# A change to a kernel

A Trainium2 kernel in raw Bass. Each change is traced through the code before it is run; then its result is given, and at the end why.

## The inputs

From the reference program:

~~~python
D_MODEL = 2048
BATCH = 1
SEQ = 256
DEPTH = 2
DEC_BATCH = 8
DEC_SEQ = 4
PAST_LEN = 1024
PAGE_SIZE = 128
NORM_EPS = 1e-6
NEG_INF = -1e30
MIX_WIDTH = D_MODEL
D_CONV = MIX_WIDTH // 2
CONV_WIDTH = 31
GLA_HEADS = 4
GLA_DV = MIX_WIDTH // 2
GLA_DK = GLA_DV // 2
GLA_HK = GLA_DK // GLA_HEADS
GLA_HV = GLA_DV // GLA_HEADS
GLA_RANK = 16
GLA_GATE_NORM = 16.0
GLA_CHUNK = 64
D_SGU = MIX_WIDTH // 2
SGU_GROUPS = 4
SGU_GD = D_SGU // SGU_GROUPS
SGU_CHUNK = 128
ATT_HD = 64
ATT_HEADS = (MIX_WIDTH // 2) // ATT_HD
ATT_KV_HEADS = 2
ATT_REP = ATT_HEADS // ATT_KV_HEADS
ATT_WIDTH = ATT_HEADS * ATT_HD
KV_WIDTH = ATT_KV_HEADS * ATT_HD
WINDOW = 128
D_FF = ((8 * D_MODEL + 3 * 256 - 1) // (3 * 256)) * 256
IN_AB = 2 * D_CONV + 2 * GLA_DK + 2 * GLA_DV + GLA_RANK
IN_CD = 2 * D_SGU + ATT_WIDTH + 2 * KV_WIDTH
kernel_name = 'hybrid_conv_gla_sgu_swa_step'
_drawn_inputs = setup_inputs
def setup_inputs(seed: int = 0) -> dict:
    key = jax.random.key(seed)
    ks = iter(jax.random.split(key, 40))
    d = D_MODEL
    wb = min(WINDOW, PAST_LEN)
    def nrm(shape, s):
        return jax.random.normal(next(ks), shape, jnp.float32) * s
    return {
        'x_prompt': nrm((BATCH, SEQ, d), 1.0),
        'x_sample': nrm((DEC_BATCH, DEC_SEQ, d), 1.0),
        'c_prompt': nrm((BATCH, d), 1.0),
        'c_sample': nrm((DEC_BATCH, d), 1.0),
        'state_conv': nrm((DEC_BATCH, CONV_WIDTH - 1, D_CONV), 0.5),
        'state_gla': nrm((DEC_BATCH, GLA_HEADS, GLA_HK, GLA_HV), 1.0),
        'cache_k': nrm((DEC_BATCH, wb, ATT_KV_HEADS, ATT_HD), 1.0),
        'cache_v': nrm((DEC_BATCH, wb, ATT_KV_HEADS, ATT_HD), 1.0),
        'w_ada': nrm((DEPTH, d, 6 * d), 0.5 * d ** -0.5),
        'b_ada': nrm((DEPTH, 6 * d), 0.02),
        'g_mix': 1.0 + nrm((DEPTH, d), 0.05),
        'g_ffn': 1.0 + nrm((DEPTH, d), 0.05),
        'w_in_ab': nrm((d, IN_AB), d ** -0.5),
        'conv_w': nrm((CONV_WIDTH, D_CONV), CONV_WIDTH ** -0.5),
        'conv_b': nrm((D_CONV,), 0.02),
        'conv_ln_g': 1.0 + nrm((D_CONV,), 0.05),
        'conv_ln_b': nrm((D_CONV,), 0.02),
        'gla_w_gate': nrm((GLA_RANK, GLA_DK), GLA_RANK ** -0.5),
        'gla_b_gate': nrm((GLA_DK,), 0.02),
        'gla_g_norm': 1.0 + nrm((GLA_HV,), 0.05),
        'w_in_cd': nrm((d, IN_CD), d ** -0.5),
        'sgu_w': nrm((SGU_GROUPS, SGU_CHUNK, SGU_CHUNK), SGU_CHUNK ** -0.5),
        'sgu_b': 1.0 + nrm((SGU_GROUPS, SGU_CHUNK), 0.05),
        'sgu_ln_g': 1.0 + nrm((D_SGU,), 0.05),
        'sgu_ln_b': nrm((D_SGU,), 0.02),
        'att_sinks': nrm((ATT_HEADS,), 1.0),
        'w_out': nrm((DEPTH, MIX_WIDTH, d), MIX_WIDTH ** -0.5),
        'w_ffn_gate': nrm((DEPTH, d, D_FF), d ** -0.5),
        'w_ffn_up': nrm((DEPTH, d, D_FF), d ** -0.5),
        'w_ffn_down': nrm((DEPTH, D_FF, d), D_FF ** -0.5),
        'g_final': 1.0 + nrm((d,), 0.05),
    }
def setup_inputs(seed=0):
    import zlib
    import numpy as np
    out = dict(_drawn_inputs(seed))
    spreads = {}
    factors = {'g_ffn': 2.784,
     'conv_b': 8.0,
     'conv_ln_g': 6.766,
     'conv_ln_b': 23.521,
     'gla_b_gate': 6.276,
     'gla_g_norm': 7.521,
     'sgu_b': 7.628,
     'sgu_ln_b': 2.85,
     'att_sinks': 3.144}
    for name, (base, spread) in spreads.items():
        noise = np.random.default_rng([zlib.crc32(name.encode()), seed]).standard_normal(out[name].shape)
        drawn = base * np.exp(spread * noise) if base else spread * noise
        out[name] = __import__('jax').numpy.asarray(drawn.astype(out[name].dtype))
    for name, factor in factors.items():
        out[name] = (out[name] * factor).astype(out[name].dtype)
    return out
~~~

## The kernel

This version passes the check below. Parts that the changes do not touch are left out, as marked.

~~~python
from contextlib import ExitStack
import concourse.bass as bass
from concourse import mybir
import numpy as np
F32 = mybir.dt.float32
F32R = mybir.dt.float32r
U32 = mybir.dt.uint32
ALU = mybir.AluOpType
ACT = mybir.ActivationFunctionType
AX = mybir.AxisListType
P = 128
D = 2048
KT = D // P
NP_TOK = 256
NSEQ, TS = 8, 4
T = NP_TOK + NSEQ * TS
# ... lines 17 to 24 left out
HEADS = 4
SLOT = 2 * KT * P
ADA_N = 512
UNITS = 6 * D // ADA_N
# ... lines 29 to 34 stand in the diff
GELU_2C = 2.0 * (2.0 / np.pi) ** 0.5
GELU_K = GELU_2C * 0.044715
NEG = -1e30
# ... lines 38 to 40 left out
for _name, _n in (("g_mix", 2 * KT), ("g_ffn", 2 * KT), ("g_final", KT), ("conv_b", CT), ("conv_ln_g", CT),
                  ("conv_ln_b", CT), ("gla_b_gate", HEADS), ("gla_g_norm", 2), ("sgu_ln_g", CT), ("sgu_ln_b", CT),
# ... lines 43 to 46 left out
class Seg:
    def __init__(self, kind, layer, bodies, m, first, pair0=None, idle=0, group=0):
        self.kind, self.layer, self.bodies, self.m = kind, layer, bodies, m
        self.first = first
        self.pair0, self.idle = pair0, idle
        self.group = group
        self.steps = bodies * m
        self.ktiles = BLK // 2 if kind == "down" else KT
        self.two = kind != "down"
        self.width = 2 * self.ktiles * P
        self.act_links = {"gate": 4, "gu": 4, "sgu": 4}.get(kind, 0)
        self.dve_links = {"gate": TAPS + 1, "zconv": TAPS + 1, "gu": 2, "out": 4,
                          "down": 2 if group else 4}.get(kind, 0)
def plan():
    segs, norm = [], "norm"
    segs += [Seg("gate", 0, 4, 2, 0, 0, 4), Seg("zconv", 0, 4, 2, 8, 4),
             Seg("z", 0, 2, 2, 16, 12, group=16)]
    segs += ["mix0", Seg("out", 0, 4, 2, 0, MIX_PAIRS), norm]
    for layer in range(2):
# ... lines 66 to 77 stand in the diff
SEGS = [s for s in PLAN if isinstance(s, Seg)]
_n = _sig = _gel = _x = 0
_q = KT
for _s in SEGS:
    _s.n0, _s.sig0, _s.gel0, _s.q0, _s.x0 = _n, _sig, _gel, _q, _x
    _n += _s.steps
    if _s.kind in ("gate", "gu"):
        _sig += _s.steps
    if _s.kind == "sgu":
        _sig += _s.steps
        _gel += _s.steps
    if _s.kind == "z":
        _q += CT
    if _s.kind == "out" or _s.kind == "down" and _s.group:
# ... lines 92 to 94 left out
for _a, _b in zip(SEGS, SEGS[1:] + [None]):
    _a.next = _b
_kinds = set()
for _s in SEGS:
    _s.opens = _s.kind not in _kinds and _s.kind in ("gate", "out", "gu")
# ... lines 100 to 106 stand in the diff
        RESTARTS.append(_b.n0)
    if isinstance(_a, Seg):
        _a.norm_next = len(RESTARTS) + 1 if _b == "norm" else None
        _a.mixed_next = _b in ("mix0", "mix1")
        _a.then_wait = _a.kind != "sgu" and (not isinstance(_b, Seg) or _a.kind == "down")
ATT = []
for _i in range(4):
# ... lines 114 to 119 stand in the diff
SQUARES = [0, 16, 24, 40, 56, 72, 88]
PE_SQUARES = [39, 55, 71, 87]
# ... lines 122 to 125 left out
GLA_A = 4 * PRE + 2 * MIX_PAIRS
# ... lines 127 to 130 left out
def taken_by_pe(q):
    return sum(q > last for last in PE_SQUARES)
def lin(i, per, c):
    return c if i is None else i * per + c
class Links:
    def __init__(self, eng, sem):
        self.eng, self.sem, self.n, self.i, self.per = eng, sem, 0, None, 0
    def value(self, n):
        return n if self.i is None else self.i * self.per + n
    def mark(self, ins):
        ins.then_inc(self.sem, 1)
        self.n += 1
        return self.n
    def wait(self, n):
        self.eng.wait_ge(self.sem, self.value(n))
# ... lines 146 to 153 left out
def build(nc, t, o):
    ctx = ExitStack()
    with ctx:
        def sb(name, shape, dt=F32, stack=ctx):
            return stack.enter_context(nc.sbuf_tensor(name, shape, dt))
        sems = {}
        def sem(name):
            if name not in sems:
                sems[name] = ctx.enter_context(nc.semaphore(name))
            return sems[name]
        x = sb("x", [P, KT, T])
        with ExitStack() as a:
            act_hi = sb("act_hi", [P, KT, T], F32R, stack=a)
            act_lo = sb("act_lo", [P, KT, T], F32R, stack=a)
        with ExitStack() as a:
            free_hi = sb("free_hi", [P, KT * T], stack=a)
            free_lo = sb("free_lo", [P, KT * T], stack=a)
        sb("operand", [P, 2 * KT * T])
        raw = sb("raw", [P, 2, SLOT])
        with ExitStack() as a:
            w_hi = sb("w_hi", [P, 2, SLOT // 2], F32R, stack=a)
        with ExitStack() as a:
# ... lines 176 to 191 left out
        with ExitStack() as a:
            aring = sb("aring", [P, 2, 4 * ADA_N], stack=a)
# ... lines 194 to 212 left out
        with ExitStack() as a:
            g_low = sb("g_low", [P, 512], stack=a)
        sb("adarow_home", [P, ADA_N])
# ... lines 216 to 227 left out
        with ExitStack() as a:
            amod = sb("amod", [P, KT, S9], stack=a)
        with ExitStack() as a:
            tile_stats = sb("tile_stats", [P, 3, CT, 6], stack=a)
        sb("amod_home", [P, KT * S9])
        with ExitStack() as a:
# ... lines 234 to 236 left out
            wgate = sb("wgate", [16, HEADS * P], stack=a)
# ... lines 238 to 243 left out
        with ExitStack() as a:
# ... lines 245 to 262 left out
        with ExitStack() as a:
            hid_hi = sb("hid_hi", [P, BLK, T], F32R, stack=a)
            hid_lo = sb("hid_lo", [P, BLK, T], F32R, stack=a)
        with ExitStack() as a:
            sb("under_z20", [P, 20 * T], stack=a)
            taps_prod = sb("taps_prod", [P, TS, NSEQ, TAPS], stack=a)
        with ExitStack() as a:
            tn = sb("tn", [P, 2, 4, T], stack=a)
            hist = sb("hist", [P, CT, NSEQ * HIST], stack=a)
        with ExitStack() as a:
# ... lines 273 to 278 stand in the diff
        sb("region", [P, 51968 // 4])
        ps = ctx.enter_context(nc.psum_tensor("ps", [P, 8, 512], F32))
        SNEW_BANKS = 0, 1, 5, 6
# ... lines 282 to 286 left out
        amod_ready = sem("amod_ready")
        part_done, part_hi, part_split, first_hi = (sem(name) for name in ("part_done", "part_hi", "part_split", "first_hi"))
        rows_set, g_turned, g_ready, w_sums, rows_ready, bias_set = (
            sem(name) for name in ("rows_set", "g_turned", "g_ready", "w_sums", "rows_ready", "bias_set"))
        zv_turned, zv_ready, stats_ready, vn_ready, wr_ready, sguv_turned, turn_set = (
            sem(name) for name in ("zv_turned", "zv_ready", "stats_ready", "vn_ready", "wr_ready", "sguv_turned", "turn_set"))
        sel2_ready = sem("sel2_ready")
# ... lines 294 to 299 stand in the diff
         cache_stored, centred, cond_landed, cond_log, cond_ready, cond_sig, cond_terms, consts_landed,
         conv_affined, conv_log, conv_ready, conv_sig, conv_stored, conv_terms, conv_y, drained, dve_links,
         e_ready, exps, gelu_arg, gelu_sq, gla_rs, gla_y, gla_yy, gsig_log, gsig_ready, gsig_terms,
         gstate_stored, half_done, hi_done, hid_hi_done, hid_ready, history_landed, history_zero, kl_ready,
# ... lines 304 to 310 left out
         x_updated, y_ready, yd_ready) = (
            sem(name) for name in (
                "act_links", "act_ready", "ada_biased", "ada_cols", "ada_rows", "ada_used", "att_ready",
# ... lines 314 to 317 left out
                "half_done", "hi_done", "hid_hi_done", "hid_ready", "history_landed", "history_zero", "kl_ready",
# ... lines 319 to 327 left out
        src = {"gate": t["w_ab"], "zconv": t["w_ab"], "z": t["w_ab"], "kv": t["w_cd"],
               "q": t["w_cd"], "sgu": t["w_cd"], "out": t["w_out"], "gu": t["w_gu"], "down": t["w_dn"]}
        LAYER_STEPS = {"out": KT // 2, "gu": FF_T, "down": 2 * KT}
        def flat(ap):
            return ap.rearrange("p a n -> p (a n)")
        def at(buf, j, lo=0, hi=None):
            hi = buf.shape[-1] if hi is None else hi
# ... lines 335 to 347 left out
                return (sqb[:, 0], sqb[:, 1], sg[:, 0], sg[:, 1])[q % 4]
            return sqb[:, q % 2]
# ... lines 350 to 356 stand in the diff
            return lin(u[0], 1, u[1])
        def steps_of(seg, i, base):
            for j in range(seg.m):
                k = seg.m * base + j
                yield lin(i, seg.m, seg.n0 + k), (seg.n0 + k) % 2, lin(i, seg.m, k)
# ... lines 362 to 383 left out
        def mix_bank(g):
            return (4, 2 * (1 - OUT1.n0 % 2), 6, 4)[g]
        geb_of = [free_lo[:, j * T:(j + 1) * T] for j in (KT - 4, KT - 2)]
        gkl_of = [free_lo[:, j * T:(j + 1) * T] for j in (KT - 3, KT - 1)]
        gb, la_terms_of, la_sum = (free_hi[:, j * T:(j + 1) * T] for j in (KT - 4, KT - 2, KT - 1))
        def pre_slot(s):
            return aring[:, s] if s < 2 else pre_ring[:, s - 2]
        def pair_of(seg, ls):
            if seg.pair0 is None or ls < seg.idle:
                return None
            return seg.pair0 + ls - seg.idle
        def ends_double(seg, ls):
            p = pair_of(seg, ls)
            return p is not None and p % 4 == 3
        def opens_kernel(seg, i, base):
            return seg is SEGS[0] and i is None and base == 0
        block = ctx.enter_context(nc.Block())
        @block.sync
        def _(sp):
            def load_step(seg, n, par, ls):
                rows = src[seg.kind][bass.ds(ls + (seg.first + seg.layer * LAYER_STEPS.get(seg.kind, 0)), 1)]
                rows = rows.rearrange("a p n -> p (a n)")
                w = seg.width // 2
                for h in range(2):
                    if not (isinstance(n, int) and n < 2):
                        sp.wait_ge(split_done, n * 2 + (h - 3))
# ... lines 410 to 418 stand in the diff
                    sp.wait_ge(ada_used, unit_no(u) * 4 + (s - 3))
                rows = t["w_ada"][bass.ds(unit_no(u) * 4 + s, 1)]
                sp.dma_start(pre_slot(s), rows.rearrange("a p n -> p (a n)")).then_inc(cond_w_landed[s], 16)
            def body(seg, i, base, last=False):
                for j, (n, par, ls) in enumerate(steps_of(seg, i, base)):
                    if opens_kernel(seg, i, base) and j == 0:
                        open_layer0()
                    elif j == 0 and base == 0 and i is None and seg.kind == "out":
                        pass
                    elif not (last and j == seg.m - 1):
                        load_step(seg, n + 1, 1 - par, ls + 1)
                    elif seg.next:
# ... lines 431 to 436 stand in the diff
                sp.wait_ge(zr_split, 2)
                load_step(SEGS[0], 1, 1, 1)
                sp.wait_ge(ada_used, 4 * PRE)
# ... lines 440 to 443 left out
            def mix0():
                for h in range(HEADS):
                    if h < 2:
                        sp.wait_ge(ada_used, GLA_A + h - 1)
                    else:
                        sp.wait_ge(state_stored, 16 * (h - 1))
                    sp.dma_start(aring[:, h % 2, :], t["state_glaT"][h]).then_inc(ada_landed[h % 2], 16)
# ... lines 451 to 454 left out
                store_states(HEADS - 1)
                sp.wait_ge(state_stored, 16 * HEADS)
# ... lines 457 to 461 left out
            def store_states(h):
# ... lines 463 to 465 left out
                sp.dma_start(o["gla_s"][h], aring[:, h % 2, :]).then_inc(state_stored, 16)
# ... lines 467 to 489 left out
            for u in range(4, PRE):
                for s in range(4):
                    load_pre((None, u), s)
                if u == 4:
                    load_step(SEGS[0], 0, 0, 0)
            for seg, after in zip(PLAN, PLAN[1:] + [None]):
                if seg in ("mix0", "mix1"):
                    load_step(after, after.n0 + 1, (after.n0 + 1) % 2, 1)
                if seg == "mix0":
                    mix0()
                elif seg == "mix1":
                    mix1()
# ... lines 502 to 507 stand in the diff
                        bj = VEC["sgu_ln_b"]
                        sp.dma_start(mix_a[65:66, :], t["sgu_bT"].rearrange("a g t -> a (g t)")).then_inc(mix1_consts, 16)
# ... lines 510 to 526 left out
            sp.wait_ge(gstate_stored, 16 * HEADS)
# ... lines 528 to 530 left out
        def _(pool):
# ... lines 532 to 536 left out
            def sum_squares(n, q):
                for k in range(n - (q + n - 1 in PE_SQUARES)):
                    pool.wait_ge(sq_ready, q + k + 1)
                    if k == 0:
                        if q:
                            pool.wait_ge(stat_ready, SQUARES.index(q))
# ... lines 543 to 566 left out
        def _(pe):
            sets = [0]
            stats = [0]
            def half(seg, n, par, h, first, hidden=None):
# ... lines 571 to 573 left out
                if in_parts:
                    pe.wait_ge(part_split, RESTARTS.index(n - 1) + 1)
# ... lines 576 to 593 left out
                mm.then_inc(half_done, 1)
# ... lines 595 to 597 left out
            def out_part(n, par, h, kts):
# ... lines 599 to 606 left out
                if kts[0] == 0:
                    mm.then_inc(half_done, 1)
            def att_scores(u):
# ... lines 610 to 614 left out
                if blk == 2:
                    pe.wait_ge(kv_landed, 32)
                    pe.wait_ge(qs_ready, 1)
                    for s in range(4 * r0, 4 * r0 + 4):
                        for g in range(2):
                            gp = slice(64 * g, 64 * g + 64)
                            to = ps[32 * (s % 4):32 * (s % 4) + 32, 4 + g, 0:KEYS]
                            rows = qs[gp, s].rearrange("p r t -> p (r t)")
                            pe.matmul(to[:, 0:P], rows, kcache[gp, s, :], start=True, stop=True)
                            mm = pe.matmul(to[:, P:KEYS], rows, zkv[gp, 0, NP_TOK:T], start=True, stop=True)
                else:
                    pe.wait_ge(drained, Q_SEG.n0 + r0 // 2 + 1)
# ... lines 627 to 655 left out
            def att_values(u):
# ... lines 657 to 663 left out
                if blk == 2:
                    for s in range(4 * r0, 4 * r0 + 4):
                        for g in range(2):
# ... lines 667 to 669 left out
                            rows = to[dims, 32 * (s % 4):32 * (s % 4) + 32]
                            pe.matmul(rows, vcache[:, s, dims], ptp[:, cols], start=True, stop=False)
                            mm = pe.matmul(rows, vnew[:, dims], ptp[0:32, cols_new], start=False, stop=True)
# ... lines 673 to 680 left out
            def att_point(p):
# ... lines 682 to 684 left out
                    att_scores(p)
                if 2 <= p < len(ATT) + 2:
# ... lines 687 to 692 stand in the diff
                gj = VEC["sgu_ln_g"]
                for j in range(CT):
# ... lines 695 to 704 left out
            def turn_values(j):
                pe.wait_ge(drained, SGU_SEG.n0 + j + 1)
# ... lines 707 to 732 left out
            def restart(n, par):
                pe.wait_ge(drained, n - 1)
                for k0, k1 in SETS:
                    pe.wait_ge(act_ready, sets[0] * KT + k1)
                    for h in range(2):
# ... lines 738 to 747 left out
                        if k1 == KT:
                            mm.then_inc(half_done, 1)
            def ada_slot(u, s):
# ... lines 751 to 753 left out
                for j in range(4):
                    mm = pe.matmul(ps[32 * j:32 * j + 32, ADA_BANK, :], cond[:, 4 * s + j, :],
                                   pre_slot(s)[:, j * ADA_N:(j + 1) * ADA_N], start=(s == 0), stop=(s == 3))
                mm.then_inc(ada_used, 1)
            def ada_pair(p):
# ... lines 759 to 772 stand in the diff
            def double_turn(d):
                pe.wait_ge(ada_rows, PRE + d + 1)
                pe.wait_ge(ada_biased, PRE + d)
                if d == 0:
                    pe.wait_ge(sel2_ready, 2)
                for q in range(4):
                    mm = pe.matmul(ps[:, SEL_BANK, 18 * q:18 * q + 18], adarow[:, q * P:(q + 1) * P], sel2[:],
                                   start=True, stop=True)
                mm.then_inc(ada_cols, 1)
            def ada_turn(u):
                pe.wait_ge(ada_rows, unit_no(u) + 1)
                if not first_unit(u):
                    pe.wait_ge(ada_biased, unit_no(u))
# ... lines 786 to 809 left out
            def body(seg, i, base, first=False, hidden=None):
                for j, (n, par, ls) in enumerate(steps_of(seg, i, base)):
                    p = pair_of(seg, ls)
                    if opens_kernel(seg, i, base):
                        if j == 0:
                            continue
                        pe.wait_ge(zr_drained, 1)
                    if first and seg.kind == "out" and seg.layer and j == 0:
                        out_part(n, par, 0, range(CT))
                        out_part(n, par, 1, range(CT))
# ... lines 820 to 828 stand in the diff
                        ada_pair(p)
                    if att_point_of(seg, ls, 0) is not None:
                        att_point(att_point_of(seg, ls, 0))
                    half(seg, n, par, 1, first and j == 0, hidden if j == 0 else None)
# ... lines 833 to 841 left out
                    if att_point_of(seg, ls, 1) is not None:
# ... lines 843 to 845 left out
                    if ends_double(seg, ls):
                        double_turn(p // 4)
            def opening(g):
                tiles_g = range(4 * g, 4 * g + 4)
                def gate_half(h):
# ... lines 851 to 858 left out
                    if g == 3:
                        mm.then_inc(half_done, 1)
# ... lines 861 to 873 left out
            def mix0():
# ... lines 875 to 879 left out
                pe.wait_ge(drained, Z_SEG.n0 + Z_SEG.steps)
                pe.wait_ge(rstd_ready, 2)
                for h in range(HEADS):
# ... lines 883 to 886 left out
                    else:
                        pe.wait_ge(ada_biased, PRE + MIX_PAIRS // 4)
# ... lines 889 to 913 left out
                    pe.wait_ge(ada_landed[h % 2], 16 * (MIX_PAIRS + h // 2 + 1))
# ... lines 915 to 922 left out
                    for c in range(4):
                        rows = slice(64 * (c % 2), 64 * (c % 2) + 64)
# ... lines 925 to 948 left out
                    for r in range(2):
                        for s in range(4):
                            rows = slice(32 * s, 32 * s + 32)
# ... lines 952 to 958 left out
                pe.wait_ge(snew_used, 2 * HEADS)
                pe.wait_ge(gla_y, HEADS)
                pe.wait_ge(gla_rs, HEADS)
            def mix1(after):
# ... lines 963 to 971 left out
                for h in range(2):
                    pe.wait_ge(split_done, after.n0 * 2 + h + 1)
# ... lines 974 to 1033 left out
        def _(act):
            L = Links(act, act_links)
            sums = [0]
            def split(seg, n, par, h):
                act.wait_ge(weights_landed[2 * par + h], (n - par) * 8 + 16)
                if not (isinstance(n, int) and n == 0):
                    act.wait_ge(half_done, n * 2 + (h - 1))
                w = seg.width // 2
                act.activation(w_hi[:, h, 0:w], raw[:, par, h * KT * P:h * KT * P + w], ACT.Copy).then_inc(hi_done, 1)
            def high_part(seg, n, par, h, k0, k1):
                act.wait_ge(weights_landed[2 * par + h], (n - par) * 8 + 16)
                at0 = h * KT * P
                return act.activation(w_hi[:, h, k0 * P:k1 * P], raw[:, par, at0 + k0 * P:at0 + k1 * P], ACT.Copy)
            def split_behind_restart(seg, n, par):
                act.wait_ge(part_done, RESTARTS.index(n - 1) + 1)
                high_part(seg, n, par, 0, 0, EARLY).then_inc(part_hi, 1)
                act.wait_ge(half_done, n * 2 - 1)
# ... lines 1051 to 1065 left out
            def epilogue(seg, n, par, ls, tiles=None):
                b0, b1 = ps[:, 2 * par, 0:T], ps[:, 2 * par + 1, 0:T]
                act.wait_ge(half_done, n * 2 + (1 if tiles == (0,) else 2))
                act.wait_ge(drained, n)
                if seg.kind in ("zconv", "z"):
                    act.activation(at(z, ls * 2 + seg.group), b0, ACT.Copy)
                    act.activation(at(z, ls * 2 + (seg.group + 1)), b1, ACT.Copy).then_inc(drained, 1)
# ... lines 1073 to 1078 left out
                elif seg.kind in ("gate", "gu"):
# ... lines 1080 to 1083 left out
                    if seg.kind == "gu":
                        act.wait_ge(drained, n + 1)
                        act.activation(at(hid_hi, ls + seg.first % BLK), prod[:], ACT.Copy).then_inc(hid_hi_done, 1)
# ... lines 1087 to 1093 left out
                elif seg.kind == "out" or seg.group:
                    for b in range(2 if seg.two else 1):
# ... lines 1096 to 1101 left out
                        act.activation(sqb[:, b if seg.two else (seg.q0 + par + seg.n0) % 2], at(x, j), ACT.Square).then_inc(sq_ready, 1)
                        if seg.layer and seg.group:
                            act.activation(at(x, j), at(x, j), ACT.Copy, scale=flat_at(vec, j + VEC["g_final"])) \
                                .then_inc(x_scaled, 1)
            def ada_copy(u):
                act.wait_ge(ada_used, unit_no(u) * 4 + 4)
# ... lines 1108 to 1110 left out
            def double_copy(d):
                act.wait_ge(ada_used, 4 * PRE + 8 * (d + 1))
                act.wait_ge(ada_cols, PRE + d)
                act.activation(adarow[:], ps[:, ADA_BANK, :], ACT.Copy).then_inc(ada_rows, 1)
# ... lines 1115 to 1142 left out
            def body(seg, i, base, last=False):
                for j, (n, par, ls) in enumerate(steps_of(seg, i, base)):
                    end = last and j == seg.m - 1
                    nxt = seg.next if end else seg
# ... lines 1147 to 1153 left out
                    if nxt and isinstance(n, int) and n in RESTARTS:
# ... lines 1155 to 1159 left out
                    if opens_kernel(seg, i, base) and j == 0:
                        act.wait_ge(zr_done, 1)
# ... lines 1162 to 1167 stand in the diff
                            conv_silu(k)
                    if seg.kind == "z" and ls == 3:
                        for k in range(2, CT // 2 + 1):
                            conv_silu(k)
                    if att_point_of(seg, ls, 0) is not None:
# ... lines 1173 to 1175 left out
                    first_done = end and seg.norm_next and seg.kind == "out"
                    if first_done:
                        epilogue(seg, n, par, ls, (0,))
                    if nxt and end and seg.norm_next:
                        act.wait_ge(half_done, n * 2 + 2)
                        high_part(nxt, n + 1, 1 - par, 1, 0, CT).then_inc(first_hi, 1)
                    if seg.kind == "sgu":
# ... lines 1183 to 1186 left out
                        if att_point_of(seg, ls, 1) is not None:
# ... lines 1188 to 1191 left out
                    if seg.kind == "q" and att_point_of(seg, ls, 1) is not None:
# ... lines 1193 to 1195 left out
                    if nxt and end and seg.norm_next:
# ... lines 1197 to 1204 left out
            def norm_group(k, g):
                layer, part = divmod(k, 2)
                shift = layer * 96 + part * 48
# ... lines 1208 to 1210 left out
                for b in range(k1 - k0):
                    j = k0 + b
# ... lines 1213 to 1218 stand in the diff
                def gate_terms(h):
                    act.wait_ge(la_ready, h + 1)
# ... lines 1221 to 1238 left out
                for h in range(HEADS):
# ... lines 1240 to 1247 left out
                    if h < HEADS - 1:
# ... lines 1249 to 1256 left out
                    if h < HEADS - 1:
# ... lines 1258 to 1260 left out
                act.wait_ge(gstate_stored, 16 * HEADS)
                act.wait_ge(conv_stored, 16 * (CT + 1))
                split(after, after.n0, after.n0 % 2, 1)
# ... lines 1264 to 1291 left out
            def weight_rows():
                act.wait_ge(w_sums, 1)
                rows = mix_a[64:65, :].rearrange("a (g t) -> a g t", t=T)
# ... lines 1295 to 1304 left out
            def mix1(after):
# ... lines 1306 to 1316 left out
                act.wait_ge(half_done, 2 * after.n0)
# ... lines 1318 to 1353 left out
            norms = 1
# ... lines 1355 to 1373 left out
        def _(dve):
# ... lines 1375 to 1380 left out
            def low_part(seg, n, par, h, k0, k1):
                at0 = h * KT * P
                return dve.tensor_tensor(w_lo[:, h, k0 * P:k1 * P], raw[:, par, at0 + k0 * P:at0 + k1 * P],
                                         w_hi[:, h, k0 * P:k1 * P].bitcast(F32), ALU.subtract)
            def split_lo_behind_restart(seg, n, par):
                dve.wait_ge(part_hi, RESTARTS.index(n - 1) + 1)
# ... lines 1387 to 1409 left out
            def first_tile(seg, n, par, ls):
                dve.wait_ge(half_done, n * 2 + 1)
                dve.wait_ge(drained, n)
                resid(seg, ps[:, 2 * par, 0:T], ls * 2, 0, None, x_updated)
            def epilogue(seg, n, par, ls, first_done=False):
# ... lines 1415 to 1417 left out
                dve.wait_ge(half_done, n * 2 + 2)
# ... lines 1419 to 1454 left out
                else:
                    resid(seg, b0, ls, 0, drained, x_updated if seg.group else None)
            def conv(j, taps, marks):
# ... lines 1458 to 1469 left out
                for k in taps:
# ... lines 1471 to 1479 left out
                    if k == 0:
                        marks[0] = L.mark(dve.tensor_scalar(acc, row, wk, flat_at(vec, j + VEC["conv_b"]), ALU.mult, ALU.add))
                        continue
# ... lines 1483 to 1487 left out
            def ada_bias(u):
                dve.wait_ge(ada_cols, unit_no(u) + 1)
                b = bass.ds(unit_no(u) * 4 + VEC["b_ada"], 4)
                dve.tensor_tensor(mods[:, bass.ds(unit_no(u) * 4, 4), :],
                                  ps[:, SEL_BANK, 0:64].rearrange("p (q s) -> p q s", s=16)[:, :, 0:S9],
                                  vec[:, b].unsqueeze(2).to_broadcast([P, 4, S9]), ALU.add).then_inc(ada_biased, 1)
            def double_bias(d):
                dve.wait_ge(ada_cols, PRE + d + 1)
                at0 = DOUBLES[d] * 4
                cols = ps[:, SEL_BANK, 0:72].rearrange("p (q u s) -> p u q s", q=4, s=S9)
                for r in range(2):
                    b = VEC["b_ada"] + at0 + 4 * r
                    ins = dve.tensor_tensor(mods[:, at0 + 4 * r:at0 + 4 * r + 4, :], cols[:, r],
                                            vec[:, b:b + 4].unsqueeze(2).to_broadcast([P, 4, S9]), ALU.add)
                ins.then_inc(ada_biased, 1)
            def body(seg, i, base, last=False):
                marks = [0, 0]
                convolves, opening = seg.kind in ("gate", "zconv"), seg.kind == "gate" and i is None and base == 0
                tile = lin(i, 1, base + (4 if seg.kind == "zconv" else 0))
                for j, (n, par, ls) in enumerate(steps_of(seg, i, base)):
                    end = last and j == seg.m - 1
                    nxt = seg.next if end else seg
                    hurry = end and seg.then_wait
                    if nxt:
                        if isinstance(n, int) and n in RESTARTS:
                            split_lo_behind_restart(nxt, n + 1, 1 - par)
# ... lines 1514 to 1520 stand in the diff
                        if seg.kind == "z" and ls == 2:
                            for k in range(2):
# ... lines 1523 to 1528 left out
                        if att_point_of(seg, ls, 0) is not None:
# ... lines 1530 to 1540 left out
                    if seg.kind == "sgu":
                        if ls:
                            value_stats(ls - 1)
                        if att_point_of(seg, ls, 1) is not None:
                            att_slot(att_point_of(seg, ls, 1))
                    epilogue(seg, n, par, ls, seg.kind == "out" and end)
                    if seg.kind == "q" and att_point_of(seg, ls, 1) is not None:
                        att_slot(att_point_of(seg, ls, 1))
                    if seg is OUT1 and ls_is_first(i, ls):
                        values_out()
                    if nxt and end and seg.norm_next:
                        dve.wait_ge(first_hi, seg.norm_next)
                        low_part(nxt, n + 1, 1 - par, 1, 0, CT)
                        dve.wait_ge(hi_done, n * 2 + 4)
                        low_part(nxt, n + 1, 1 - par, 1, CT, KT).then_inc(split_done, 1)
                    elif nxt and hurry and not seg.mixed_next:
# ... lines 1557 to 1562 stand in the diff
                        conv(tile, range(16), marks)
                    elif convolves:
                        conv(tile, range(8, 16) if j == 0 else range(24, TAPS) if not opening else range(20, TAPS), marks)
            def scales(k, first, last):
                layer, part = divmod(k, 2)
                scale = layer * 96 + part * 48 + KT
                g = VEC["g_ffn" if part else "g_mix"] + KT * layer
                dve.scalar_tensor_tensor(amod[:, first:last, :], mods[:, scale + first:scale + last, :], 1.0,
                                         vec[:, g + first:g + last].unsqueeze(2).to_broadcast([P, last - first, S9]),
                                         ALU.add, ALU.mult).then_inc(amod_ready, (last - first) // 4)
# ... lines 1573 to 1580 left out
            def samples(k, g):
                layer, part = divmod(k, 2)
                shift = layer * 96 + part * 48
# ... lines 1584 to 1626 left out
            def samples_affine():
                gj, bj = VEC["conv_ln_g"], VEC["conv_ln_b"]
                rows = y_all_s
# ... lines 1630 to 1632 left out
                dve.tensor_tensor(rows, rows, b, ALU.add).then_inc(conv_affined, 1)
# ... lines 1634 to 1650 left out
            def mix0(after):
# ... lines 1652 to 1670 left out
                dve.wait_ge(half_done, 2 * (Z_SEG.n0 + Z_SEG.steps))
# ... lines 1672 to 1677 left out
                dve.wait_ge(drained, Z_SEG.n0 + Z_SEG.steps)
# ... lines 1679 to 1682 left out
                for h in range(HEADS):
# ... lines 1684 to 1688 left out
                    for c in range(2):
                        rows = slice(64 * c, 64 * c + 64)
# ... lines 1691 to 1735 left out
                dve.wait_ge(gstate_stored, 16 * HEADS)
# ... lines 1737 to 1809 left out
            def gather_samples():
                dve.wait_ge(drained, Q_SEG.n0 + Q_SEG.steps)
                dve.tensor_copy(qs[:], zq[:, :, NP_TOK:T].rearrange("p r (b t) -> p b r t", t=TS)).then_inc(qs_ready, 1)
            def mix1(after):
# ... lines 1814 to 1827 left out
                def low(g):
                    dve.wait_ge(mixhi_done, CT + HEADS + 2 + g)
# ... lines 1830 to 1832 left out
                dve.wait_ge(mixhi_done, CT + HEADS + 1)
# ... lines 1834 to 1851 left out
            for r in range(2):
                rows = slice(64 * r, 64 * r + 64)
                dve.tensor_copy(sel2[rows, S9 * r:S9 * r + S9], sel[rows]).then_inc(sel2_ready, 1)
# ... lines 1855 to 1865 left out
            for g in range(4):
                ada_bias((None, 4 + g))
                dve.wait_ge(ada_biased, 5 + g)
# ... lines 1869 to 1871 left out
                if g == 0:
                    split_lo(SEGS[0], 0, 0, 0)
                    split_lo(SEGS[0], 0, 0, 1)
                if g < 2:
                    scaled(0, g + 2)
# ... lines 1877 to 1883 stand in the diff
                    norms += 1
                elif seg == "mix0":
# ... lines 1886 to 1888 left out
                else:
                    if seg.kind == "kv":
# ... lines 1891 to 1907 left out
def kernel(**inputs):
# ... lines 1909 to 1917 left out
    f["w_ada"] = a["w_ada"].reshape(2, 4, 4, P, UNITS, ADA_N).transpose(0, 4, 1, 3, 2, 5).reshape(8 * UNITS, P, 4 * ADA_N)
# ... lines 1919 to 1924 left out
    u, v, q, kv = tiles(cd[:, 0:CT * P]), tiles(cd[:, CT * P:q0]), tiles(q), tiles(cd[:, kv0:])
    f["w_cd"] = np.concatenate([paired(kv[0:1], kv[1:2]), paired(q[0::2], q[1::2]), paired(u, v)])
# ... lines 1927 to 1934 left out
    f["state_glaT"] = a["state_gla"].transpose(1, 2, 0, 3).reshape(HEADS, P, NSEQ * 256)
# ... lines 1936 to 1951 left out
    rows = np.arange(P)[:, None, None]
# ... lines 1953 to 1992 left out
~~~

## The check

Each version is built for the chip and then run in the instruction-level simulator with its race detector on. The run must end, and the outputs must be finite and agree with the reference within bounds. A version can fail by a data race, a semaphore race, a deadlock, NaN or inf, wrong values, a read of memory that it has not written, or a refusal by the build. The simulator fills memory that was never written with NaN and refuses most reads of bytes that still belong to an earlier tile.

## Change 1, to the kernel above

~~~diff
--- before.py
+++ after.py
@@ -29,6 +29,8 @@
 PRE = 8
 PAIRS = 80
 MIX_PAIRS = 16
+UNDER_NORM = {1: (24, 25), 2: (77, 78, 79)}
+SIDE_PAIRS = 24, 25, 77, 78
 DOUBLES = [8, 10, 16, 18, 12, 14] + list(range(20, 48, 2))
 KEYS = P + NSEQ * TS
 EPS = 1e-6
@@ -66,12 +68,12 @@
         if layer:
             segs += [Seg("kv", 1, 1, 1, 0), Seg("q", 1, 2, 2, 1), Seg("sgu", 1, 4, 2, 5), "mix1",
                      Seg("out", 1, 4, 2, 0), norm]
-        segs += [Seg("gu", layer, 11, 2, 0, None if layer else 24),
-                 Seg("down", layer, 8, 2, 0, None if layer else 46)]
+        segs += [Seg("gu", layer, 11, 2, 0, None if layer else 26),
+                 Seg("down", layer, 8, 2, 0, None if layer else 48)]
         if layer:
             segs += [Seg("gu", 1, 11, 2, 22)]
         else:
-            segs += [Seg("gu", 0, 9, 2, 22, 62), Seg("gu", 0, 2, 2, 40)]
+            segs += [Seg("gu", 0, 7, 2, 22, 64, 1), Seg("gu", 0, 4, 2, 36)]
         segs += [Seg("down", layer, 8, 2, 16, group=1), norm]
     return segs
 PLAN = plan()
@@ -100,7 +102,8 @@
     _kinds.add(_s.kind)
     _s.unrolled = _s.pair0 is not None or _s.kind in ("q", "sgu")
     _s.peel = _s.bodies - 1 if _s.unrolled else int(_s.bodies == 2 or _s.opens or _s.kind == "out" or
-                                                    _s.kind == "gu" and _s.first == 0)
+                                                    _s.kind == "gu" and _s.first == 0 or
+                                                    _s.kind == "down" and _s.group and not _s.layer)
 RESTARTS = []
 for _a, _b in zip(PLAN, PLAN[1:]):
     if _a == "norm":
@@ -114,6 +117,8 @@
     ATT += [(0, 2 * _i, 2), (1, 2 * _i, 1), (1, 2 * _i + 1, 1)]
 ATT += [(2, 0, 0), (2, 1, 0)]
 Q_SEG = next(s for s in SEGS if s.kind == "q")
+OUT0 = next(s for s in SEGS if s.kind == "out")
+DOWN0 = next(s for s in SEGS if s.kind == "down" and s.group)
 OUT1 = next(s for s in SEGS if s.kind == "out" and s.layer)
 SGU_SEG = next(s for s in SEGS if s.kind == "sgu")
 Z_SEG = next(s for s in SEGS if s.kind == "z")
@@ -273,6 +278,9 @@
             sb("under_tn", [P, 2 * 4 * T], stack=a)
             pre_ring = sb("pre_ring", [P, 2, 4 * ADA_N], stack=a)
         with ExitStack() as a:
+            sb("under_side", [P, 4800], stack=a)
+            side = sb("side", [P, 2, 2, 4 * ADA_N], stack=a)
+        with ExitStack() as a:
             sb("under_uext", [P, 24 * T], stack=a)
             zr_hi = sb("zr_hi", [P, KT * P], F32R, stack=a)
             zr_lo = sb("zr_lo", [P, KT * P], F32R, stack=a)
@@ -294,6 +302,7 @@
         zr_landed, zr_hi_done, zr_split, zr_done, zr_drained = (sem(name) for name in zr_hist)
         weights_landed = [sem(f"weights_landed{i}") for i in range(4)]
         ada_landed = [sem("ada_landed0"), sem("ada_landed1")]
+        side_landed = {p: sem(f"side_landed{p}") for p in SIDE_PAIRS}
         cond_w_landed = [sem(f"cond_w_landed{s}") for s in range(4)]
         y_stored, x_scaled = sem("y_stored"), sem("x_scaled")
         (act_links, act_ready, ada_biased, ada_cols, ada_rows, ada_used, att_ready, att_turned, b_ready,
@@ -350,7 +359,17 @@
         y_all = uext[:, :, 0:NP_TOK]
         y_all_s = uext[:, :, UW:UE].rearrange("p c (b w) -> p c b w", w=SW)[:, :, :, 0:TS]
         def pair_uses(p):
-            return p + 1 + (HEADS // 2 if p >= MIX_PAIRS else 0)
+            return p + 1 - sum(q < p for q in SIDE_PAIRS) + (HEADS // 2 if p >= MIX_PAIRS else 0)
+        def unit_of(p, r):
+            n = 4 * ADA_N
+            if p in UNDER_NORM[1]:
+                return side[:, p - UNDER_NORM[1][0], r]
+            if p in SIDE_PAIRS:
+                at0 = 0 if p == UNDER_NORM[2][0] else KT * T - n
+                return (free_hi, free_lo)[r][:, at0:at0 + n]
+            return aring[:, r, :]
+        def norm_pairs(seg):
+            return UNDER_NORM.get(RESTARTS.index(seg.n0) + 1, ()) if seg.n0 in RESTARTS else ()
         def first_unit(u):
             return u[0] is None and u[1] == 0
         def unit_no(u):
@@ -410,9 +429,13 @@
                     sp.dma_start(raw[:, par, h * KT * P:h * KT * P + w], rows[:, h * w:(h + 1) * w]) \
                         .then_inc(weights_landed[2 * par + h], 16)
             def load_pair(p):
+                before = max((q for q in range(p) if q not in SIDE_PAIRS), default=None)
                 for r in range(2):
-                    sp.wait_ge(ada_used, 4 * PRE + 2 * p - 1 + r if p else 4 * PRE - 3 + r)
                     rows = t["w_ada"][(DOUBLES[p // 4] + r) * 4 + p % 4]
+                    if p in SIDE_PAIRS:
+                        sp.dma_start(unit_of(p, r), rows).then_inc(side_landed[p], 16)
+                        continue
+                    sp.wait_ge(ada_used, 4 * PRE + 2 * before + 1 + r if p else 4 * PRE - 3 + r)
                     sp.dma_start(aring[:, r, :], rows).then_inc(ada_landed[r], 16)
             def load_pre(u, s):
                 if not first_unit(u):
@@ -431,6 +454,14 @@
                         load_step(seg.next, n + 1, 1 - par, 0)
                     if pair_of(seg, ls) is not None:
                         load_pair(pair_of(seg, ls))
+                    if seg is OUT0 and ls in (4, 6):
+                        sp.wait_ge(half_done, 2 * seg.n0 + 2)
+                        load_pair(UNDER_NORM[1][ls // 2 - 2])
+                    if seg is DOWN0 and i is None and ls in (0, 1):
+                        sp.wait_ge(half_done, 2 * seg.n0)
+                        load_pair(UNDER_NORM[2][ls])
+                        if ls:
+                            load_pair(UNDER_NORM[2][2])
                     if seg is OUT1 and i is None and base == 0 and j == 1:
                         store_values()
             def open_layer0():
@@ -502,6 +533,7 @@
                 elif seg != "norm":
                     if seg.kind == "q":
                         sp.wait_ge(rows_set, 1)
+                        sp.wait_ge(ada_used, 4 * PRE + 2 * PAIRS)
                         for name, place in (("dist", dist[:]), ("bias_s", bias_s[:]), ("sinks", sinks[:]), ("sgu_wT", wsp[:]),
                                             ("sgu_wsT", wsp_s)):
                             sp.dma_start(place, t[name]).then_inc(mix1_consts, 16)
@@ -687,6 +719,7 @@
                     att_turns(p - 2)
             def new_values():
                 pe.wait_ge(drained, Q_SEG.n0)
+                pe.wait_ge(ada_biased, PRE + PAIRS // 4)
                 for c in range(2):
                     pe.transpose(ps[:, 6, c * P:(c + 1) * P], zkv[:, 1, c * P:(c + 1) * P], ident[:])
                 pe.transpose(ps[0:32, 6, 256:384], zkv[:, 1, NP_TOK:T], ident[:]).then_inc(vtok1_turned, 1)
@@ -759,14 +792,17 @@
                 d, s = divmod(p, 4)
                 if s == 0:
                     pe.wait_ge(ada_rows, PRE + d)
-                for r in range(2):
-                    pe.wait_ge(ada_landed[r], 16 * pair_uses(p))
+                if p in SIDE_PAIRS:
+                    pe.wait_ge(side_landed[p], 32)
+                else:
+                    for r in range(2):
+                        pe.wait_ge(ada_landed[r], 16 * pair_uses(p))
                 for j0 in (0, 2):
                     for r in range(2):
                         for j in (j0, j0 + 1):
                             rows = 32 * (2 * r + j - j0)
                             mm = pe.matmul(ps[rows:rows + 32, ADA_BANK, :], cond[:, 4 * s + j, :],
-                                           aring[:, r, j * ADA_N:(j + 1) * ADA_N], start=(s == 0 and j0 == 0),
+                                           unit_of(p, r)[:, j * ADA_N:(j + 1) * ADA_N], start=(s == 0 and j0 == 0),
                                            stop=(s == 3 and j0 == 2))
                         if j0 == 2:
                             mm.then_inc(ada_used, 1)
@@ -820,9 +856,13 @@
                         turn_samples()
                         continue
                     if first and n in RESTARTS:
+                        for q in norm_pairs(seg):
+                            ada_pair(q)
                         if p is not None:
                             ada_pair(p)
                         restart(n, par)
+                        if seg.kind == "kv" and norm_pairs(seg):
+                            double_turn(PAIRS // 4 - 1)
                         continue
                     half(seg, n, par, 0, first and j == 0, hidden if j == 0 else None)
                     if p is not None:
@@ -1162,6 +1202,8 @@
                         act.activation(zr[:], ps[0:16, ZR_BANK, 0:T], ACT.Copy).then_inc(zr_drained, 1)
                     if ends_double(seg, ls):
                         double_copy(pair_of(seg, ls) // 4)
+                    if seg.kind == "kv":
+                        double_copy(PAIRS // 4 - 1)
                     if seg.kind == "z" and ls == 2:
                         act.wait_ge(conv_affined, 2)
                         for k in range(2):
@@ -1213,6 +1255,8 @@
                     ins = act.activation(tn[:, g % 2, b, 0:NP_TOK], tn[:, g % 2, b, 0:NP_TOK], ACT.Identity,
                                          scale=amod[:, j, 0:1], bias=mods[:, shift + j, 0:1])
                 L.link(ins)
+                if k == 2 and g in (0, 2):
+                    act.wait_ge(ada_used, 4 * PRE + 2 * UNDER_NORM[2][g // 2] + 2)
                 act.wait_ge(tn_samples, set_no(k, g) + 1)
                 act.activation(act_hi[:, k0:k1, :], tn[:, g % 2, 0:k1 - k0], ACT.Copy).then_inc(nhi_done, 1)
             def mix0(after):
@@ -1514,7 +1558,7 @@
                         else:
                             split_lo(nxt, n + 1, 1 - par, 0)
                         if end and seg.norm_next:
-                            dve.wait_ge(ada_biased, PRE + (4 if seg.norm_next == 1 else 20))
+                            dve.wait_ge(ada_biased, PRE + {1: 4, 2: 19}.get(seg.norm_next, 20))
                             scales(seg.norm_next, 0, KT)
                             if seg.kind == "out":
                                 first_tile(seg, n, par, ls)
@@ -1557,6 +1601,8 @@
                         split_lo(nxt, n + 1, 1 - par, 1)
                     if ends_double(seg, ls):
                         double_bias(pair_of(seg, ls) // 4)
+                    if seg.kind == "kv":
+                        double_bias(PAIRS // 4 - 1)
                     if convolves and opening and j == 0:
                         dve.wait_ge(drained, n + 1)
                         dve.wait_ge(history_zero, 1 + CT)
@@ -1877,7 +1923,7 @@
             norms = 1
             for seg, after in zip(PLAN, PLAN[1:] + [None]):
                 if seg == "norm":
-                    dve.wait_ge(ada_biased, PRE + (6 if norms == 1 else 20))
+                    dve.wait_ge(ada_biased, PRE + {1: 6, 2: 19}.get(norms, 20))
                     if norms == 3:
                         dve.wait_ge(sguv_stored, 16)
                     norm(norms, final=norms == 4)
~~~

### Trace

1. The diff, hunk by hunk.
 - Constants: `UNDER_NORM`, `SIDE_PAIRS = 24, 25, 77, 78`.
 - Plan: layer-0 pair starts 26, 48, 64 (idle 1); the gu tail becomes 7 + 4 bodies. The grouped layer-0 down gets `peel` 1. New names `OUT0`, `DOWN0`.
 - Memory: `side` [P,2,2,2048] in the region, behind `under_side` [P,4800]. Four `side_landed` semaphores.
 - Helpers: `pair_uses`, `unit_of`, `norm_pairs`; pairs 77 and 78 live in `free_hi`/`free_lo`.
 - SP: `load_pair`, loads in OUT0 and DOWN0, an `ada_used` wait before the q constants.
 - PE: an `ada_biased` wait in `new_values`, side operands in `ada_pair`, pairs before `restart`, `double_turn(19)` after kv's restart.
 - ACT: `double_copy(19)` in kv, an `ada_used` wait in `norm_group`.
 - DVE: thresholds 19/20, `double_bias(19)` in kv.

2. Pair coverage. gate, zconv, z and out take pairs 0 to 23. Under norm 1: 24, 25. gu (22 steps) takes 26 to 47, down (16 steps) 48 to 63, gu with idle 1 (14 steps) 64 to 76. Under norm 2: 77, 78, 79. Every pair occurs once, in rising order on PE. The gu tiles are 22 + 14 + 8 = 44, and `first` 36 gives hid tiles 14 to 21 of 22. Step numbers: out 20 to 27, gu 28, down 50, gu 66, gu 80, down 88 to 103, kv 104, q 105. RESTARTS is 28, 104 and the layer-1 gu, so `norm_pairs` picks the intended segments.

3. aring counts. Pair p leaves `ada_used` at 32 + 2p + 2. Pair 26 waits with `before` = 23 for 79 + r, exactly the two ends of pair 23. Pair 27 waits for 85 + r, the ends of 26. Pair 79 has `before` = 76 and waits for 185 + r. Landed counts: pair 26 wants 27 − 2 + 2 = 27 uses, and 24 pairs plus two GLA loads precede it; pair 79 wants 80 − 4 + 2 = 78, and 75 + 2 precede it. These close.

4. Side semaphores. Two DMAs share each one, and PE waits for 32, their full sum. The Trainium skill's DMA page warns that an intermediate count says nothing about which bytes landed; only the full count is used here.

5. `side` size and lifetime. 4800·4 + 8192·4 = 19200 + 32768 = 51968 bytes, exactly `region`. `tn` [P,2,4,T] fills 2304 floats and `hist` 1920 more, ending at 4224 if they start the region as `under_tn` suggests; that is below 4800. SP waits for `half_done` 2·20+2 = 42, so out step 0 is through and mix0's operands have been consumed; ACT's `gstate_stored` and `conv_stored` waits precede a split that out needs. Could hid overwrite `side` too early? `hid_lo` tile 0 starts at float 6336, inside pair 24. Its writer follows the `half_done` of step 28, which PE raises in `restart` after pairs 24 and 25. The Trainium skill's TensorE page says matmuls complete in program order, so this closes.

6. Free operand areas. 16·288 = 4608 floats. Pair 77 takes 0:2048 (tiles 0 to 7) in both planes, pair 78 takes 2560:4608 (from within tile 8). SP waits for `half_done` 176, so all 88 steps before DOWN0 have finished, including the last gu reads of act; down reads hid. Norm 2 overwrites them: ACT waits at g = 0 for 32+154+2 = 188 (pair 77 done) and at g = 2 for 190 (pair 78 done), before writing `act_hi`. The DVE low part needs the high part that follows; its lines are left out.

7. DOWN0 loads. With peel 1 the first body has i None and base 0, so `ls in (0, 1)` compares integers; the last body has ls 14 and 15; looped bodies short-circuit on `i is None`. Does SP block itself? Weights for step 88 are issued before, and step 89 needs splits only up to 87, so PE can reach 176.

8. Norm 1 order. `ada_pair(24)` waits for `ada_rows` PRE+6, given by `double_copy(5)` in out's last step. Pair 27 falls on gu ls 1, where `double_copy(6)` wants 88 and PE supplies it between the halves of step 29. No circle.

9. kv circle test. PE runs 77, 78, 79 with no `s == 0` wait, then `restart`. ACT's group waits need only those pairs. `double_copy(19)` wants `ada_used` 192 and `ada_cols` PRE+19, both earlier than `double_turn(19)`. That turn wants `ada_rows` PRE+20 from that copy and `ada_biased` PRE+19 from double 18. `double_bias(19)` follows the turn. Each wait points backwards.

10. Values before use. Double 19 is units 46 and 47, tiles 184 to 191: the end of layer 1's ffn gate. Norm 2 reads shift 96 and scale 112 onward, so threshold 19 suffices; norm 3 still waits for 20.

11. PSUM. Pair 76 opens double 19 with start, and pairs 77 to 79 continue it across DOWN0 and the norm's statistics. Does something else start a group in ADA_BANK meanwhile? The bank constants are left out. The earlier plan already issued pair 24 in front of `restart` beside norm 1, with ADA_BANK active there. `double_turn` makes PE wait for the copy, and `new_values` waits for PRE+20 before writing bank 6, so the late reads of ADA_BANK and SEL_BANK are fenced there.

12. Reuse of aring and cond. Pair 79 reads aring later than before. SP's constants now wait for 192, which fences those writes. DVE has code at `if seg.kind == "kv":` ahead of the body, and the loads of `kcache`/`vcache` are also unseen; their addresses are left out. No printed line shows such a write on aring, adarow or cond before pair 79 ends, though norm 2's own waits reach only 190.

13. The riskiest new access is the overwrite of `free_hi`/`free_lo`, closed by the 188 and 190 waits in `norm_group`. Counts, spaces and dependency order all close on printed lines. The residual risk is a race with an unseen aliased buffer during kv. The forecast is a pass.

Verdict before the run: it passes the check (chance of passing: 66 in 100).

### Result

The version passed the check. It also gave the right result on a Trainium2 chip.

## Why change 1 passed

A near version deadlocked:

~~~text
DeadlockException: Deadlock detected!
simulate(): machine quiescent with 43 timeline(s) still parked — deadlock:
  core 0 I-11113: parked on SemWait { wait: SyncWait { sync_type: semaphore, id: 132, ant_name: Some("side_landed77"), wait_mode: sem_ge_imm, wait_value: Some(32), wait_reg: None }, receive_overhead_ns: 29 }
  core 0 I-1519: parked on SemWait { wait: SyncWait { sync_type: semaphore, id: 191, ant_name: Some("mix1_consts"), wait_mode: sem_ge_imm, wait_value: Some(112), wait_reg: None }, receive_overhead_ns: 35 }
[cut]
~~~

From that version to this one:

~~~diff
--- before.py
+++ after.py
@@ -103,5 +103,6 @@
     _s.unrolled = _s.pair0 is not None or _s.kind in ("q", "sgu")
     _s.peel = _s.bodies - 1 if _s.unrolled else int(_s.bodies == 2 or _s.opens or _s.kind == "out" or
-                                                    _s.kind == "gu" and _s.first == 0)
+                                                    _s.kind == "gu" and _s.first == 0 or
+                                                    _s.kind == "down" and _s.group and not _s.layer)
 RESTARTS = []
 for _a, _b in zip(PLAN, PLAN[1:]):
~~~

`DOWN0` has 8 bodies of 2 steps, no `pair0`, and a kind that does not unroll. SP issues pairs 77, 78 and 79 only under `if seg is DOWN0 and i is None and ls in (0, 1)`. Here `_s.kind == "down" and _s.group and not _s.layer` makes `peel` 1, so the first body is traced outside the runtime loop with `i` None and `ls` 0 and 1. The first load waits for `half_done` 176, all 88 earlier steps, before it overwrites `free_hi` and `free_lo`.

The near version lacks that term. Its `peel` is 0, the first two steps lie in the loop, `i is None` is false there, and no instruction for the three loads is emitted. PE still runs `ada_pair(77)` before kv's `restart` and waits for `side_landed[p]` at 32: the message shows `side_landed77` parked at 32. `ada_used` then stays at 32 + 154 = 186, so SP's wait for 4·8 + 2·80 = 192 before the q constants cannot be met. ACT's wait for 188 in `norm_group` cannot be met either, and it holds DVE short of `rows_set`, for which SP waits ahead of the 192: that is the likely reason for the parked `mix1_consts` wait.

The rule comes from the code and the message: every load that PE waits for must be emitted. The driver that turns `peel` into bodies is left out; the one-line difference between the runs supports this reading.

The trace in hindsight. Step 7 decided it: it ties `peel` 1 to `i` None and base 0, and notes that looped bodies short-circuit. It relied on the left-out loop driver, which the pair of runs supports. Step 13 is false in "Counts, spaces and dependency order all close on printed lines": step 6 leaves the DVE low part to omitted lines, step 11 the bank constants, step 12 the cache addresses. Step 13 also ranks the overwrite of the free planes as riskiest, while the near version failed on the peel. The recounted numbers of steps 2 to 10 (42, 176, 188, 190, 192 and the pair ranges) hold. The passed check, values and race detector together, settles, for the simulated run, the doubts about ADA_BANK and aliased buffers during kv; the chip run shows a right result there.

To carry over. When a load is emitted under a build-time test such as `i is None`, check that the segment's `peel` makes that test true for the steps meant, and that every semaphore wait added on PE has its load actually emitted.
